# PSUM bank layout of the RWKV chunk solve: products of the two row halves assigned to banks by half

A Trainium2 kernel in raw Bass, reviewed for correctness before it was run.

## The reference

~~~python
import jax
import jax.numpy as jnp
from jax import lax
import numpy as np
D_MODEL = 1024
BATCH = 1
SEQ = 1024
DEPTH = 2
DEC_BATCH = 8
DEC_SEQ = 16
PAST_LEN = 256
CHUNK = 64
QBLOCK = 128
RMS_EPS = 1e-6
NEG_BIG = -1e30
RWKV_HEADS = 8
RWKV_HEAD_DIM = 64
RWKV_WIDTH = RWKV_HEADS * RWKV_HEAD_DIM
DECAY_LORA = 64
AAA_LORA = 64
RWKV_SHIFT_WIDTH = 3 * RWKV_WIDTH + DECAY_LORA + AAA_LORA
GN_EPS = 64e-5
MLA_HEADS = 8
MLA_NOPE = 64
MLA_ROPE = 32
MLA_V = 64
MLA_Q_LORA = 384
MLA_KV_LORA = 256
MLA_WIDTH = MLA_HEADS * MLA_V
ROPE_THETA = 10000.0
SB_HEADS = 8
SB_HEAD_DIM = 64
SB_WIDTH = SB_HEADS * SB_HEAD_DIM
N_BRANCH = 3
IN_SIZES = (RWKV_SHIFT_WIDTH, RWKV_WIDTH, MLA_Q_LORA, MLA_KV_LORA, MLA_ROPE, MLA_WIDTH,
            SB_WIDTH, SB_WIDTH, SB_WIDTH, SB_WIDTH, N_BRANCH * D_MODEL)
D_IN = (RWKV_SHIFT_WIDTH + RWKV_WIDTH + MLA_Q_LORA + MLA_KV_LORA + MLA_ROPE + MLA_WIDTH
        + 4 * SB_WIDTH + N_BRANCH * D_MODEL)
RWKV_SIZES = (RWKV_WIDTH, RWKV_WIDTH, RWKV_WIDTH, DECAY_LORA, AAA_LORA)
kernel_name = "hybrid_rwkv7_mla_stickbreaking_stream_step"
def _split(x, sizes):
    return jnp.split(x, np.cumsum(sizes)[:-1].tolist(), axis=-1)
def rms_norm(x, g, eps=RMS_EPS):
    xf = x.astype(jnp.float32)
    return xf * lax.rsqrt(jnp.mean(xf * xf, axis=-1, keepdims=True) + eps) * g.astype(jnp.float32)
def rope(x, pos):
    half = MLA_ROPE // 2
    inv = ROPE_THETA ** (-jnp.arange(half, dtype=jnp.float32) / half)
    ang = pos.astype(jnp.float32)[..., None] * inv
    cos, sin = jnp.cos(ang), jnp.sin(ang)
    x1, x2 = x[..., :half], x[..., half:]
    return jnp.concatenate([x1 * cos - x2 * sin, x1 * sin + x2 * cos], axis=-1)
def sweep_queries(fn, q, q_pos):
    T = q.shape[1]
    if T <= QBLOCK or T % QBLOCK:
        return fn(q, q_pos)
    nb = T // QBLOCK
    qb = jnp.moveaxis(q.reshape(q.shape[0], nb, QBLOCK, *q.shape[2:]), 1, 0)
    pb = q_pos.reshape(nb, QBLOCK)
    ob = lax.map(lambda args: fn(args[0], args[1]), (qb, pb))
    return jnp.moveaxis(ob, 0, 1).reshape(q.shape[0], T, *ob.shape[3:])
def chunk_softmax_attn(q, k, v, q_pos, k_pos):
    s = jnp.einsum('bqhd,bshd->bhqs', q, k).astype(jnp.float32) * (q.shape[-1] ** -0.5)
    mask = (k_pos // CHUNK)[None, :] <= (q_pos // CHUNK)[:, None]
    p = jax.nn.softmax(jnp.where(mask, s, NEG_BIG), axis=-1)
    return jnp.einsum('bhqs,bshd->bqhd', p, v.astype(jnp.float32))
def stick_breaking_attn(q, k, v, q_pos, k_pos):
    z = jnp.einsum('bqhd,bshd->bhqs', q, k).astype(jnp.float32) * (q.shape[-1] ** -0.5)
    mask = k_pos[None, :] < q_pos[:, None]
    log_1mb = jnp.where(mask, jax.nn.log_sigmoid(-z), 0.0)
    suffix = lax.cumsum(log_1mb, axis=3, reverse=True) - log_1mb
    a = jnp.where(mask, jnp.exp(jax.nn.log_sigmoid(z) + suffix), 0.0)
    return jnp.einsum('bhqs,bshd->bqhd', a, v.astype(jnp.float32))
def rwkv7_branch(p_shift, past_shift, S0, P, l):
    B, T, _ = p_shift.shape
    H, N = RWKV_HEADS, RWKV_HEAD_DIM
    prev = jnp.concatenate([past_shift.astype(p_shift.dtype), p_shift[:, :-1]], axis=1)
    xs = p_shift + (prev - p_shift) * P['rwkv_mu'][l]
    r, k, v, wd, ad = _split(xs, RWKV_SIZES)
    w_log = -jax.nn.softplus(-(P['rwkv_w0'][l] + jnp.tanh(wd) @ P['rwkv_w_up'][l])) - 0.5
    a = jax.nn.sigmoid(P['rwkv_a0'][l] + ad @ P['rwkv_a_up'][l])
    hd = lambda t: t.astype(jnp.float32).reshape(B, T, H, N)
    r, k, v, a = hd(r), hd(k), hd(v), hd(a)
    decay = jnp.exp(-jnp.exp(hd(w_log)))
    kk = k * P['rwkv_k_k'][l].reshape(H, N)
    kk = kk / jnp.maximum(jnp.sqrt(jnp.sum(kk * kk, axis=-1, keepdims=True)), 1e-12)
    k = k * (1.0 + (a - 1.0) * P['rwkv_k_a'][l].reshape(H, N))
    def step(S, inp):
        r_t, w_t, k_t, v_t, kk_t, a_t = inp
        sa = jnp.einsum('bhij,bhj->bhi', S, -kk_t)
        S = (S * w_t[:, :, None, :] + sa[..., :, None] * (kk_t * a_t)[..., None, :]
             + v_t[..., :, None] * k_t[..., None, :])
        return S, jnp.einsum('bhij,bhj->bhi', S, r_t)
    S_fin, ys = lax.scan(step, S0.astype(jnp.float32),
                         tuple(jnp.moveaxis(t, 1, 0) for t in (r, decay, k, v, kk, a)))
    y = jnp.moveaxis(ys, 0, 1)
    mu = jnp.mean(y, axis=-1, keepdims=True)
    var = jnp.mean(jnp.square(y - mu), axis=-1, keepdims=True)
    y = ((y - mu) * lax.rsqrt(var + GN_EPS)).reshape(B, T, RWKV_WIDTH) * P['rwkv_gn_g'][l] + P['rwkv_gn_b'][l]
    bonus = jnp.sum(r * k * P['rwkv_r_k'][l].reshape(H, N), axis=-1, keepdims=True) * v
    return y + bonus.reshape(B, T, RWKV_WIDTH), S_fin, p_shift[:, -1:]
def mla_branch(cq_raw, ckv_raw, kr_raw, past_ckv, past_kr, q_pos, k_pos, P, l):
    B, T, _ = cq_raw.shape
    q = (rms_norm(cq_raw, P['mla_q_norm'][l]) @ P['mla_w_uq'][l]).reshape(B, T, MLA_HEADS, MLA_NOPE + MLA_ROPE)
    q_nope = rms_norm(q[..., :MLA_NOPE], P['mla_qn_nope'][l])
    q_rope = rope(rms_norm(q[..., MLA_NOPE:], P['mla_qn_rope'][l]), q_pos[:, None])
    c_kv = rms_norm(ckv_raw, P['mla_kv_norm'][l])
    k_rope = rope(rms_norm(kr_raw, P['mla_kn_rope'][l]), q_pos)
    ckv_all = jnp.concatenate([past_ckv, c_kv], axis=1)
    kr_all = jnp.concatenate([past_kr, k_rope], axis=1)
    S = ckv_all.shape[1]
    kv = (ckv_all @ P['mla_w_ukv'][l]).reshape(B, S, MLA_HEADS, MLA_NOPE + MLA_V)
    k_nope = rms_norm(kv[..., :MLA_NOPE], P['mla_kn_nope'][l])
    v = kv[..., MLA_NOPE:]
    k = jnp.concatenate([k_nope, jnp.broadcast_to(kr_all[:, :, None, :].astype(jnp.float32),
                                                  (B, S, MLA_HEADS, MLA_ROPE))], axis=-1)
    qf = jnp.concatenate([q_nope, q_rope], axis=-1)
    o = sweep_queries(lambda qb, pb: chunk_softmax_attn(qb, k, v, pb, k_pos), qf, q_pos)
    return o.reshape(B, T, MLA_WIDTH), c_kv, k_rope
def sb_branch(q_raw, k_raw, v_raw, past_k, past_v, q_pos, k_pos):
    B, T, _ = q_raw.shape
    q = q_raw.reshape(B, T, SB_HEADS, SB_HEAD_DIM)
    k_new = k_raw.reshape(B, T, SB_HEADS, SB_HEAD_DIM)
    v_new = v_raw.reshape(B, T, SB_HEADS, SB_HEAD_DIM)
    k_all = jnp.concatenate([past_k, k_new], axis=1)
    v_all = jnp.concatenate([past_v, v_new], axis=1)
    o = sweep_queries(lambda qb, pb: stick_breaking_attn(qb, k_all, v_all, pb, k_pos), q, q_pos)
    return o.reshape(B, T, SB_WIDTH), k_new, v_new
def layer(x, c, q_pos, past, P, l):
    S0, shift0, ckv0, kr0, k0, v0 = past
    past_len = ckv0.shape[1]
    k_pos = jnp.concatenate([jnp.arange(past_len, dtype=jnp.int32), q_pos])
    mod = jax.nn.silu(c.astype(jnp.float32)) @ P['w_ada'][l] + P['b_ada'][l]
    shift, scale, gate = jnp.split(mod[:, None, :], 3, axis=-1)
    h = rms_norm(x, P['norm_g'][l]) * (1.0 + scale) + shift
    proj = h @ P['w_in'][l]
    pr, zA, cq, ckv, kr, zB, sq, sk, sv, zC, gates = _split(proj, IN_SIZES)
    yA, S1, shift1 = rwkv7_branch(pr, shift0, S0, P, l)
    yB, ckv1, kr1 = mla_branch(cq, ckv, kr, ckv0, kr0, q_pos, k_pos, P, l)
    yC, k1, v1 = sb_branch(sq, sk, sv, k0, v0, q_pos, k_pos)
    gA, gB, gC = jnp.split(jax.nn.sigmoid(gates), 3, axis=-1)
    merged = (gA * ((yA * jax.nn.silu(zA)) @ P['w_br_rwkv'][l])
              + gB * ((yB * jax.nn.silu(zB)) @ P['w_br_mla'][l])
              + gC * ((yC * jax.nn.silu(zC)) @ P['w_br_sb'][l]))
    x = x + gate * (merged @ P['w_out'][l])
    return x, (S1, shift1, ckv1, kr1, k1, v1)
def trunk(x, c, q_pos, pasts, P):
    new = []
    for l in range(DEPTH):
        x, st = layer(x, c, q_pos, pasts[l], P, l)
        new.append(st)
    stacked = [jnp.stack([st[i] for st in new], axis=0) for i in range(6)]
    return x, stacked
def setup_inputs(seed: int = 0) -> dict:
    key = jax.random.key(seed)
    ks = iter(jax.random.split(key, 48))
    f32 = jnp.float32
    def nrm(shape, scale=1.0):
        return jax.random.normal(next(ks), shape, f32) * scale
    def gain(shape):
        return 1.0 + nrm(shape, 0.05)
    D, L = D_MODEL, DEPTH
    return {
        'x_prompt': nrm((BATCH, SEQ, D)),
        'x_sample': nrm((DEC_BATCH, DEC_SEQ, D)),
        'state_rwkv_wkv': nrm((L, DEC_BATCH, RWKV_HEADS, RWKV_HEAD_DIM, RWKV_HEAD_DIM), 0.5),
        'state_rwkv_shift': nrm((L, DEC_BATCH, 1, RWKV_SHIFT_WIDTH)),
        'cache_mla_ckv': nrm((L, DEC_BATCH, PAST_LEN, MLA_KV_LORA)),
        'cache_mla_krope': nrm((L, DEC_BATCH, PAST_LEN, MLA_ROPE)),
        'cache_sb_k': nrm((L, DEC_BATCH, PAST_LEN, SB_HEADS, SB_HEAD_DIM)),
        'cache_sb_v': nrm((L, DEC_BATCH, PAST_LEN, SB_HEADS, SB_HEAD_DIM)),
        'c_prompt': nrm((BATCH, D)),
        'c_sample': nrm((DEC_BATCH, D)),
        'w_ada': nrm((L, D, 3 * D), 0.5 * D ** -0.5),
        'b_ada': nrm((L, 3 * D), 0.02),
        'norm_g': gain((L, D)),
        'w_in': nrm((L, D, D_IN), D ** -0.5),
        'rwkv_mu': jax.random.uniform(next(ks), (L, RWKV_SHIFT_WIDTH), f32),
        'rwkv_w0': nrm((L, RWKV_WIDTH), 0.5),
        'rwkv_w_up': nrm((L, DECAY_LORA, RWKV_WIDTH), 0.5 * DECAY_LORA ** -0.5),
        'rwkv_a0': nrm((L, RWKV_WIDTH), 0.5),
        'rwkv_a_up': nrm((L, AAA_LORA, RWKV_WIDTH), 0.5 * AAA_LORA ** -0.5),
        'rwkv_k_k': 0.85 + nrm((L, RWKV_WIDTH), 0.05),
        'rwkv_k_a': gain((L, RWKV_WIDTH)),
        'rwkv_r_k': nrm((L, RWKV_WIDTH), 0.1),
        'rwkv_gn_g': gain((L, RWKV_WIDTH)),
        'rwkv_gn_b': nrm((L, RWKV_WIDTH), 0.02),
        'w_br_rwkv': nrm((L, RWKV_WIDTH, D), RWKV_WIDTH ** -0.5),
        'mla_q_norm': gain((L, MLA_Q_LORA)),
        'mla_w_uq': nrm((L, MLA_Q_LORA, MLA_HEADS * (MLA_NOPE + MLA_ROPE)), MLA_Q_LORA ** -0.5),
        'mla_kv_norm': gain((L, MLA_KV_LORA)),
        'mla_w_ukv': nrm((L, MLA_KV_LORA, MLA_HEADS * (MLA_NOPE + MLA_V)), MLA_KV_LORA ** -0.5),
        'mla_qn_nope': gain((L, MLA_NOPE)),
        'mla_qn_rope': gain((L, MLA_ROPE)),
        'mla_kn_nope': gain((L, MLA_NOPE)),
        'mla_kn_rope': gain((L, MLA_ROPE)),
        'w_br_mla': nrm((L, MLA_WIDTH, D), MLA_WIDTH ** -0.5),
        'w_br_sb': nrm((L, SB_WIDTH, D), SB_WIDTH ** -0.5),
        'w_out': nrm((L, D, D), D ** -0.5),
    }
def reference(x_prompt, x_sample, state_rwkv_wkv, state_rwkv_shift, cache_mla_ckv, cache_mla_krope,
              cache_sb_k, cache_sb_v, c_prompt, c_sample, w_ada, b_ada, norm_g, w_in, rwkv_mu, rwkv_w0,
              rwkv_w_up, rwkv_a0, rwkv_a_up, rwkv_k_k, rwkv_k_a, rwkv_r_k, rwkv_gn_g, rwkv_gn_b, w_br_rwkv,
              mla_q_norm, mla_w_uq, mla_kv_norm, mla_w_ukv, mla_qn_nope, mla_qn_rope, mla_kn_nope,
              mla_kn_rope, w_br_mla, w_br_sb, w_out):
    P = dict(w_ada=w_ada, b_ada=b_ada, norm_g=norm_g, w_in=w_in, rwkv_mu=rwkv_mu, rwkv_w0=rwkv_w0,
             rwkv_w_up=rwkv_w_up, rwkv_a0=rwkv_a0, rwkv_a_up=rwkv_a_up, rwkv_k_k=rwkv_k_k,
             rwkv_k_a=rwkv_k_a, rwkv_r_k=rwkv_r_k, rwkv_gn_g=rwkv_gn_g, rwkv_gn_b=rwkv_gn_b,
             w_br_rwkv=w_br_rwkv, mla_q_norm=mla_q_norm, mla_w_uq=mla_w_uq, mla_kv_norm=mla_kv_norm,
             mla_w_ukv=mla_w_ukv, mla_qn_nope=mla_qn_nope, mla_qn_rope=mla_qn_rope,
             mla_kn_nope=mla_kn_nope, mla_kn_rope=mla_kn_rope, w_br_mla=w_br_mla, w_br_sb=w_br_sb,
             w_out=w_out)
    Bp, Tp = x_prompt.shape[0], x_prompt.shape[1]
    Bs, Ts = x_sample.shape[0], x_sample.shape[1]
    past_len = cache_mla_ckv.shape[2]
    dt = x_prompt.dtype
    empty = (jnp.zeros((Bp, RWKV_HEADS, RWKV_HEAD_DIM, RWKV_HEAD_DIM), jnp.float32),
             jnp.zeros((Bp, 1, RWKV_SHIFT_WIDTH), dt),
             jnp.zeros((Bp, 0, MLA_KV_LORA), dt),
             jnp.zeros((Bp, 0, MLA_ROPE), dt),
             jnp.zeros((Bp, 0, SB_HEADS, SB_HEAD_DIM), dt),
             jnp.zeros((Bp, 0, SB_HEADS, SB_HEAD_DIM), dt))
    pos_p = jnp.arange(Tp, dtype=jnp.int32)
    y_prompt, st_p = trunk(x_prompt, c_prompt, pos_p, [empty] * DEPTH, P)
    wkv_p, shift_p, ckv_p, krope_p, sbk_p, sbv_p = st_p
    pasts_s = [(state_rwkv_wkv[l], state_rwkv_shift[l], cache_mla_ckv[l], cache_mla_krope[l],
                cache_sb_k[l], cache_sb_v[l]) for l in range(DEPTH)]
    pos_s = past_len + jnp.arange(Ts, dtype=jnp.int32)
    y_sample, st_s = trunk(x_sample, c_sample, pos_s, pasts_s, P)
    wkv_s, shift_s, ckv_s, krope_s, sbk_s, sbv_s = st_s
    return (y_prompt, y_sample, wkv_p, shift_p, ckv_p, krope_p, sbk_p, sbv_p,
            wkv_s, shift_s, ckv_s, krope_s, sbk_s, sbv_s)
_drawn_inputs = setup_inputs
def setup_inputs(seed=0):
    import zlib
    import numpy as np
    out = dict(_drawn_inputs(seed))
    spreads = {}
    factors = {'cache_mla_ckv': 3.894,
     'cache_mla_krope': 7.368,
     'cache_sb_k': 4.172,
     'rwkv_k_k': 3.707,
     'rwkv_gn_g': 7.599,
     'rwkv_gn_b': 8.0,
     'mla_q_norm': 8.0,
     'mla_w_uq': 4.059,
     'mla_qn_nope': 8.0,
     'mla_qn_rope': 8.0,
     'mla_kn_nope': 8.0}
    for name, (base, spread) in spreads.items():
        noise = np.random.default_rng([zlib.crc32(name.encode()), seed]).standard_normal(out[name].shape)
        drawn = base * np.exp(spread * noise) if base else spread * noise
        out[name] = jnp.asarray(drawn.astype(out[name].dtype))
    for name, factor in factors.items():
        out[name] = (out[name] * factor).astype(out[name].dtype)
    return out
~~~

## The kernel before

This version passed the check below.

Parts that the change does not touch are left out, as marked.

~~~python
from contextlib import ExitStack, contextmanager
from dataclasses import dataclass
import numpy as np
import concourse.bass as bass
from concourse import mybir
ALU = mybir.AluOpType
ACT = mybir.ActivationFunctionType
AX = mybir.AxisListType
F32 = mybir.dt.float32
P = 128
D = 1024
KD = D // P
L = 2
TP = 1024
NB = 8
TS = 16
PAST = 256
T = TP + NB * TS
NT = T // P
NPT = TP // P
TG = 384
NTG = T // TG
HP = 4
RW = 1664
W0 = 512
QL, KVL, RP = 384, 256, 32
QK = 96
SK = PAST + TS
LAYERS = L
NEG = -1e30
PADW = 1 + TP + NB * (TS + 1)
G_R, G_K, G_V, G_LORA, G_ZA, G_ZB, G_SQ, G_SK, G_ZC, G_GATE = 0, 4, 8, 12, 13, 17, 21, 25, 29, 33
G_SV = G_GATE + 3 * KD
NCH = G_SV + 4
ROWS = T + NB * PAST
NRT = ROWS // P
E_HALF = float(np.exp(-0.5))
CONST_WIDTHS = [("ident", P), ("blockones", P), ("block32", P), ("sbtake", P), ("sbpass", P),
# ... lines 39 to 42 left out
CONST_AT, CONST_COLS = {}, 0
# ... lines 44 to 46 left out
CONST_RESIDENT = CONST_AT["reset"][0]
def shape_constants():
# ... lines 49 to 73 left out
    pos = np.where(t < TP, t, PAST + (t - TP) % TS).astype(np.float32)
    inv = (np.float32(10000.0) ** (-np.arange(16, dtype=np.float32) / np.float32(16))).astype(np.float32)
    ang = (inv[i % 16][:, None] * pos[None, :]).astype(np.float32)
    c["cosT"], c["sinT"] = np.cos(ang), np.sin(ang)
    take = f(np.arange(TS)[None] < row % TS)
# ... lines 79 to 88 left out
class Stages:
# ... lines 90 to 92 left out
    def stage(self, *names):
# ... lines 94 to 96 left out
        for n in names:
            sems.append(nc.alloc_semaphore(f"{n}_{self.k}", **({} if self.first is None else {"num": self.first + len(sems)})))
# ... lines 99 to 101 left out
        with ExitStack() as ctx:
            def sb(name, shape, dt=F32):
                return ctx.enter_context(nc.sbuf_tensor(f"{name}_{self.k}", shape, dt))
# ... lines 105 to 108 left out
        for s in sems:
            nc.release_semaphore(s)
def build(nc, A, O, only=None):
    with ExitStack() as ctx:
        def sbt(name, shape, dt=F32):
            return ctx.enter_context(nc.sbuf_tensor(name, shape, dt))
        S = Stages(nc)
        ps = ctx.enter_context(nc.psum_tensor("banks", [P, 8, 512], F32))
# ... lines 117 to 123 left out
        yg = nc.dram_tensor("y_gated", (3, HP, P, T), F32).ap()
        gates = nc.dram_tensor("gate_rows", (P, 2, D), F32).ap()
        zg = nc.dram_tensor("latent_gates", (HP, P, T), F32).ap()
        q_rope = nc.dram_tensor("query_rope", (2, P, T), F32).ap()
        x_copied = nc.alloc_semaphore("x_copied")
# ... lines 129 to 146 left out
def modulation(nc, S, A, l, ps, con, gates, x_state, hT):
    ident = con("ident")
    V, ACTE = nc.vector, nc.scalar
    NC, NG = 1 + NB, 3 * D // 512
# ... lines 151 to 154 left out
    with S.stage(*names) as (block, sb, (c_loaded, b_loaded, gates_stored, w0_loaded, w1_loaded, x0_loaded, x1_loaded, x2_loaded, tanh_done, silu_done, cT_ready, cT_copied,
# ... lines 156 to 159 left out
        X = sb("x_rows", [P, NT, D])
# ... lines 161 to 244 left out
                sel = con("selp") if j < 2 else con("sels")
                nc.tensor.matmul(ps[:, 3 + j, :], sel[0:NC, :], mod[:, 2 * D + 512 * (j % 2):2 * D + 512 * (j % 2) + 512],
                                 start=True, stop=True).then_inc(rows_ready, 1)
        @block.vector
        def _(dve):
            own = InOrder(dve, vec)
            def add(j):
                dve.wait_ge(mod_ready, j + 1)
                V.tensor_tensor(mod[:, 512 * j:512 * j + 512], ps[0:NC, 1 + j % 2, :], bada[:, 512 * j:512 * j + 512], ALU.add).then_inc(mod_added, 1)
            dve.wait_ge(tanh_done, 1)
            own(V.tensor_scalar(th[:, :], th[:, :], 1.0, 0.5, ALU.add, ALU.mult))
            V.tensor_tensor(c[:, :], c[:, :], th[:, :], ALU.mult).then_inc(silu_done, 1)
            dve.wait_ge(cT_ready, 1)
            V.tensor_copy(cT[:, :, :], ps[:, 0, 0:KD * NC].rearrange("p (k c) -> p k c", c=NC)).then_inc(cT_copied, 1)
            dve.wait_ge(b_loaded, 32)
            add(0)
            add(1)
            for q in range(3):
                if q >= 1:
                    add(q + 1)
                dve.wait_ge(roots_done, q + 1)
                V.reciprocal(ss[:, 3 * q:3 * q + 3], ss[:, 3 * q:3 * q + 3]).then_inc(rstd_done, 1)
                for i in range(3 * q, 3 * q + 3):
                    dve.wait_ge(x_turned, i + 1)
                    for half in range(2):
                        last = V.tensor_copy(hT[:, 4 * half:4 * half + 4, P * i:P * i + P],
                                             ps[:, 4 + 2 * (i % 2) + half, :].rearrange("p (k n) -> p k n", k=4))
                    own(last, turned_copied)
            dve.wait_ge(modT_ready, 1)
            V.tensor_copy(shiftT[:, :, :], ps[:, 0, 0:KD * NC].rearrange("p (k c) -> p k c", c=NC)).then_inc(modT_copied, 1)
            own(V.scalar_tensor_tensor(scaleT[:, :, :], ps[:, 0, KD * NC:2 * KD * NC].rearrange("p (k c) -> p k c", c=NC),
                                       1.0, g[:, :].unsqueeze(2).broadcast_to([P, KD, NC]), ALU.add, ALU.mult), modT_copied)
            dve.wait_ge(modT_copied, 2)
            for k in range(KD // 2):
                V.tensor_scalar(hT[:, k, 0:TP], hT[:, k, 0:TP], scaleT[:, k, 0:1], shiftT[:, k, 0:1], ALU.mult, ALU.add)
            new = hT[:, :, TP:T].rearrange("p k (b t) -> p k b t", t=TS)
            own(V.tensor_tensor(new, new, scaleT[:, :, 1:NC].unsqueeze(3).broadcast_to([P, KD, NB, TS]), ALU.mult))
            own(V.tensor_tensor(new, new, shiftT[:, :, 1:NC].unsqueeze(3).broadcast_to([P, KD, NB, TS]), ALU.add))
            add(4)
            add(5)
            for j in range(4):
                dve.wait_ge(rows_ready, j + 1)
                V.tensor_copy(gate[:, j // 2, 512 * (j % 2):512 * (j % 2) + 512], ps[:, 3 + j, :]).then_inc(rows_copied, 1)
def project(nc, pe, ps, banks, w, hT, ready, free, first, waits=None):
    for g in range(NTG):
        n = first + g
        if n >= len(banks):
            pe.wait_ge(free, n - len(banks) + 1)
        for k in range(KD):
            last = nc.tensor.matmul(ps[:, banks[n % len(banks)], 0:TG], w[:, k, :], hT[:, k, TG * g:TG * g + TG],
                                    start=(k == 0), stop=(k == KD - 1))
        last.then_inc(ready, 1)
def pad_parts(g):
    a = TG * g
    if a + TG <= TP:
        return [(slice(0, TG), None, slice(1 + a, 1 + a + TG))]
    return [(slice(0, TP - a), None, slice(1 + a, 1 + TP)), (slice(TP - a, TG), "s", slice(1 + TP, PADW))]
def seqs(ap):
    return ap.rearrange("p (b t) -> p b t", t=TS + 1)
def rwkv(nc, S, A, O, l, ps, con, hT, yg, zg):
    ident = con("ident")
    with ExitStack() as ctx:
        lora = ctx.enter_context(nc.sbuf_tensor("lora", [P, T], F32))
        def keep(name, shape):
            return ctx.enter_context(nc.sbuf_tensor(name, shape, F32))
        R = RwkvTiles(
            RW=[keep(f"a_r_and_w{i}", [P, NT, 6, 64]) for i in range(2)], WS=keep("w_sample", [P, P]), BK=keep("b_swapped_and_k", [P, 2, T]), vT=keep("v_transposed", [P, T]),
            bonus=[keep(f"bonus{i}", [P, T]) for i in range(2)], zs=[keep(f"silu_z{i}", [P, T]) for i in range(2)],
            pend=[keep(f"decay_of_chunk{i}", [P, TP // 64 + NB]) for i in range(2)], par=[keep(f"parameters{i}", [P, 14]) for i in range(2)],
            TM=keep("bk_and_vu_rows", [P, NT, 4, P]), SI=keep("scores_r", [P, NPT, 2, P]), SS=keep("scores_r_sample", [P, 2, 2 * P]),
            Z=keep("z_solved", [P, NT, P]), kT=keep("k_shifted", [P, T]), w=[keep(f"w_piece{i}", [P, KD, P]) for i in range(2)],
            wl=keep("w_lora", [P, P]), sh=keep("shift_in", [P, 3, NB]), S0=keep("sample_states", [P, NB * 64]), lora=lora)
        names = ("loaded", "projected", "evacuated", "shifted", "stored", "first_loaded", "vec")
        with S.stage(*names) as (block, sb, (loaded, projected, evacuated, shifted, stored, first_loaded, vec)):
            w = sb("w_lora_in", [P, KD, P])
            pad = sb("lora_padded", [P, PADW])
            d = sb("lora_difference", [P, T])
            mu = sb("lora_mu", [P, 1])
            @block.sync
            def _(sp):
                sp.dma_start(w[:, :, :], A["w_cols"][l, G_LORA]).then_inc(loaded, 16)
                sp.dma_start(mu[:, :], A["mu_lora"][l]).then_inc(loaded, 16)
                sp.dma_start(seqs(pad[:, 1 + TP:PADW])[:, :, 0], A["shift0"][l, 12], allow_slow_non_contiguous=True).then_inc(loaded, 16)
                count = load_first(sp, A, l, con, R, None, 0, first_loaded)
                sp.wait_ge(evacuated, NTG + 1)
                sp.dma_start(O["shift_p"][l, 12], pad[:, TP:TP + 1]).then_inc(stored, 16)
                sp.dma_start(O["shift_s"][l, 12], seqs(pad[:, 1 + TP:PADW])[:, :, TS], allow_slow_non_contiguous=True).then_inc(stored, 16)
                sp.wait_ge(stored, 32)
                sp.wait_ge(first_loaded, count)
            @block.tensor
            def _(pe):
                pe.wait_ge(loaded, 48)
                project(nc, pe, ps, (0, 1, 2), w, hT, projected, evacuated, 0)
            @block.scalar
            def _(act):
                for g in range(NTG):
                    act.wait_ge(projected, g + 1)
                    for a, s, b in pad_parts(g):
                        src = ps[:, g, a]
                        if s is None:
                            ins = nc.scalar.activation(pad[:, b], src, ACT.Copy)
                        else:
                            ins = nc.scalar.activation(seqs(pad[:, b])[:, :, 1:], src.rearrange("p (b t) -> p b t", t=TS), ACT.Copy)
                        ins.then_inc(evacuated, 1)
                act.wait_ge(shifted, 1)
                nc.scalar.activation(lora[0:64, :], lora[0:64, :], ACT.Tanh)
            @block.vector
            def _(dve):
                own = InOrder(dve, vec)
                own(nc.vector.memset(pad[:, 0:1], 0.0))
                own(nc.vector.memset(R.SS[:, :, :], 0.0))
                dve.wait_ge(loaded, 48)
                dve.wait_ge(evacuated, NTG + 1)
                token_shift(nc, own, pad, d, mu[:, 0:1], lora)
                nc.vector.engine_nop().then_inc(shifted, 1)
        rwkv_fused(nc, S, A, O, l, ps, con, hT, yg, zg, R, None, 0)
        for h in range(HP):
            nx = h + 1 if h + 1 < HP else None
            rwkv_solve(nc, S, A, l, ps, con, R, h, nx)
            rwkv_fused(nc, S, A, O, l, ps, con, hT, yg, zg, R, h, nx)
@dataclass
class RwkvTiles:
    RW: list
    WS: object
    BK: object
    vT: object
    bonus: list
    zs: list
    pend: list
    par: list
    TM: object
    SI: object
    SS: object
    Z: object
    kT: object
    w: list
    wl: object
    sh: object
    S0: object
    lora: object
def load_first(sp, A, l, con, R, h, nx, sem):
    n = 0
    if nx is not None:
        for dst, src in ((R.par[nx % 2][:, 0:10], A["rw_par"][l, nx]), (R.wl[:, :], A["w_lora"][l, nx]), (R.w[0][:, :, :], A["w_cols"][l, G_K + nx]),
                         (R.kT[:, :], con("reset")), (R.w[1][:, :, :], A["w_cols"][l, G_R + nx])):
            sp.dma_start(dst, src).then_inc(sem, 16)
            n += 16
        for j in range(3):
            sp.dma_start(R.sh[:, j, :], A["shift0"][l, 4 * j + nx], allow_slow_non_contiguous=True).then_inc(sem, 16)
            n += 16
    else:
        for i in range(2):
            sp.dma_start(R.w[i][:, :, :], A["w_cols"][l, G_ZB + i]).then_inc(sem, 16)
            n += 16
    if h is not None:
        sp.dma_start(R.S0[:, :], A["state0"][l, h]).then_inc(sem, 16)
        n += 16
    return n
def tile_half(ap, s):
    return ap[:, 0:TP].rearrange("p (i s n) -> p i s n", s=2, n=64)[:, :, s, :]
def half_of(rw, first, s):
    return rw[:, 0:NPT, first + 1 - s, :]
def rows_of(rw, i, first):
    return rw[:, i, first:first + 2, :].rearrange("p s n -> p (s n)")
def token_shift(nc, own, pad, d, mu, out):
    cur = [pad[:, 1:1 + TP], seqs(pad[:, 1 + TP:PADW])[:, :, 1:]]
    prev = [pad[:, 0:TP], seqs(pad[:, 1 + TP:PADW])[:, :, 0:TS]]
    dd = [d[:, 0:TP], d[:, TP:T].rearrange("p (b t) -> p b t", t=TS)]
    oo = [out[:, 0:TP], out[:, TP:T].rearrange("p (b t) -> p b t", t=TS)]
    for i in range(2):
        own(nc.vector.tensor_tensor(dd[i], prev[i], cur[i], ALU.subtract))
    for i in range(2):
        own(nc.vector.scalar_tensor_tensor(oo[i], dd[i], mu, cur[i], ALU.mult, ALU.add))
HALVES = (slice(0, 64), slice(64, P))
def rwkv_solve(nc, S, A, l, ps, con, T_, h, nx):
    ident = con("ident")
    V, mm = nc.vector, nc.tensor.matmul
    RW, BK, vT, WS = T_.RW[h % 2], T_.BK, T_.vT, T_.WS
    TM, SI, SS, Z = T_.TM, T_.SI, T_.SS, T_.Z
    names = ("rows_ready", "rows_copied", "scores_ready", "sc_masked", "masked", "akv_ready", "akv_copied", "power_ready", "power_copied",
             "e_ready", "e_added", "xg_ready", "xg_copied", "q_ready", "q_added", "w_rows", "w_ready", "w_copied", "scores_read", "first_loaded", "vec", "act_own")
    with S.stage(*names) as (block, sb, (rows_ready, rows_copied, scores_ready, sc_masked, masked, akv_ready, akv_copied, power_ready, power_copied,
                                         e_ready, e_added, xg_ready, xg_copied, q_ready, q_added, w_rows, w_ready, w_copied, scores_read, first_loaded, vec, act_own)):
        KA = [sb(f"scores_ka{s}", [P, 2, 64]) for s in range(2)]
        PW = [[sb(f"power1_{s}", [P, 2, P]) for s in range(2)], [sb("power2", [P, 2, P])] * 2, [sb("power4", [P, 2, P])] * 2]
        P8 = sb("power8", [P, 2, 64])
        ET = [sb(f"inverseT{s}", [P, 2, 64]) for s in range(2)]
        LO = [sb(f"off_diagonal{s}", [P, 2, 64]) for s in range(2)]
        RH = [sb(f"rhs{s}", [P, 2, P]) for s in range(2)]
        XG = [sb(f"x_and_g{s}", [P, 3 * P]) for s in range(2)]
        Q = sb("q", [P, 2, P])
        WP = [sb(f"w_rows{s}", [P, P]) for s in range(2)]
        X = [xg[:, 0:P].rearrange("p (h n) -> p h n", h=2) for xg in XG]
        G = [xg[:, P:3 * P].rearrange("p (h n) -> p h n", h=2) for xg in XG]
        @block.sync
        def _(sp):
            sp.wait_ge(first_loaded, load_first(sp, A, l, con, T_, h, nx, first_loaded))
        def step_bank(i):
            return 4 + 2 * (i % 2)
        def akv_bank(i, r):
            return 3
        def step(i, r, a, n):
            return ps[HALVES[r], step_bank(i), a:a + n]
        def inv(i, r, k, a, n):
            return ps[HALVES[r], step_bank(i) + 1, 2 * P * (k % 2) + a:2 * P * (k % 2) + a + n]
        out = inv
        def read_parts(i):
            return ((slice(0, P), step_bank(i)),)
        def akv_parts(i):
            return ((slice(0, P), 3),)
        def inv_parts(i, k):
            return ((slice(0, P), ps[:, step_bank(i) + 1, 2 * P * (k % 2):2 * P * (k % 2) + P]),)
        def out_parts(i, k):
            return ((slice(0, P), ps[:, step_bank(i) + 1, 2 * P * (k % 2):2 * P * (k % 2) + 2 * P]),)
        def by_head(ap):
            return ap.rearrange("p (h n) -> p h n", h=2)
        @block.tensor
        def _(pe):
            def scores(i):
                if not 0 <= i < NT:
                    return
                if i >= 1:
                    pe.wait_ge(masked, i)
                    pe.wait_ge(scores_read, i)
                for q in range(2):
                    for r in range(2):
                        tok = slice(P * i + 64 * r, P * i + 64 * r + 64)
                        a = 1 - r if q == 1 and i < NPT else r
                        for hh, hc in enumerate(HALVES):
                            mm(ps[HALVES[r], hh, P * q:P * q + P].rearrange("p (s n) -> p s n", s=2), BK[hc, q, tok], RW[hc, i, a:a + 4:3, :], start=True, stop=True)
                for r in range(2):
                    tok = slice(P * i + 64 * r, P * i + 64 * r + 64)
                    for hh, hc in enumerate(HALVES):
                        last = mm(ps[HALVES[r], hh, 2 * P:2 * P + 64], RW[hc, i, r, :], BK[hc, 0, tok], start=True, stop=True)
                last.then_inc(scores_ready, 1)
            def rows(i):
                if not 0 <= i < NT:
                    return
                if i >= 1:
                    pe.wait_ge(akv_copied, i)
                tile, turn = slice(P * i, P * i + P), nc.tensor.transpose
                first, second = slice(P * i, P * i + 64), slice(P * i + 64, P * i + P)
                turn(ps[:, 3, 0:P], rows_of(RW, i, 0), ident)
                turn(ps[:, 3, 3 * P:4 * P], vT[:, tile], ident)
                if i == NPT:
                    turn(ps[:, 3, P:2 * P], BK[:, 0, tile], ident)
                    last = turn(ps[:, 3, 2 * P:3 * P], BK[:, 1, tile], ident)
                else:
                    mm(ps[0:64, 3, P:2 * P], BK[:, 1, first], ident, start=True, stop=True)
                    mm(ps[64:P, 3, P:2 * P], BK[:, 0, second], ident, start=True, stop=True)
                    mm(ps[0:64, 3, 2 * P:3 * P], BK[:, 0, first], ident, start=True, stop=True)
                    last = mm(ps[64:P, 3, 2 * P:3 * P], BK[:, 1, second], ident, start=True, stop=True)
                last.then_inc(rows_ready, 1)
            def akv(i):
                if not 0 <= i < NT:
                    return
                pe.wait_ge(sc_masked, i + 1)
                pe.wait_ge(rows_copied, i + 1)
                for hh, hc in enumerate(HALVES):
                    for c, cc in enumerate(HALVES):
                        r = 1 - c if i < NPT else c
                        last = mm(ps[HALVES[r], akv_bank(i, r), 64 * hh:64 * hh + 64], KA[i % 2][cc, hh, :], TM[cc, i, 2, hc], start=True, stop=True)
                last.then_inc(akv_ready, 1)
            def power(i, n):
                for hh in range(2):
                    for r, rc in enumerate(HALVES):
                        m, mt = PW[n][i % 2][rc, hh, 0:64], PW[n][i % 2][rc, hh, 64:P]
                        if n < 2:
                            mm(step(i, r, P * hh, 64), mt, m, start=True, stop=True)
                        else:
                            last = mm(step(i, r, 64 * hh, 64), mt, m, start=True, stop=True)
                    for r, rc in enumerate(HALVES):
                        m, mt = PW[n][i % 2][rc, hh, 0:64], PW[n][i % 2][rc, hh, 64:P]
                        if n < 2:
                            last = mm(step(i, r, P * hh + 64, 64), m, mt, start=True, stop=True)
                last.then_inc(power_ready, 1)
            def inverse(i, k):
                for hh in range(2):
                    for r, rc in enumerate(HALVES):
                        p = P8[rc, hh, :] if k == 2 else PW[k + 1][i % 2][rc, hh, 0:64]
                        last = mm(inv(i, r, k, 64 * hh, 64), p, ET[i % 2][rc, hh, :], start=True, stop=True)
                last.then_inc(e_ready, 1)
            def turn(i, k):
                if not 0 <= i < NT:
                    return
                if k == 0:
                    pe.wait_ge(masked, i + 1)
                    if i >= 2:
                        pe.wait_ge(w_copied, i - 1)
                    power(i, 0)
                elif k <= 2:
                    pe.wait_ge(power_copied, 3 * i + k)
                    power(i, k)
                    if k == 2:
                        pe.wait_ge(e_added, 3 * i + 1)
                    inverse(i, k - 1)
                elif k == 3:
                    pe.wait_ge(power_copied, 3 * i + 3)
                    pe.wait_ge(e_added, 3 * i + 2)
                    inverse(i, 2)
                elif k == 4:
                    pe.wait_ge(e_added, 3 * i + 3)
                    pe.wait_ge(akv_copied, i + 1)
                    for hh in range(2):
                        if i < NPT:
                            for r, rc in enumerate(HALVES):
                                mm(step(i, r, 64 * hh, 64), LO[i % 2][rc, hh, :], ET[i % 2][rc, hh, :], start=True, stop=True)
                        for r, rc in enumerate(HALVES):
                            last = mm(step(i, r, P + P * hh, P), ET[i % 2][rc, hh, :], RH[i % 2][rc, hh, :], start=True, stop=True)
                    last.then_inc(xg_ready, 1)
                elif k <= 7:
                    if i == NPT:
                        return
                    if k == 5:
                        pe.wait_ge(xg_copied, i + 1)
                    else:
                        pe.wait_ge(q_added, 2 * i + k - 5)
                    for hh in range(2):
                        for r, rc in enumerate(HALVES):
                            rhs = G[i % 2][rc, hh, :] if k == 5 else Q[rc, hh, :]
                            last = mm(out(i, r, k, P * hh, P), X[i % 2][rc, hh, :], rhs, start=True, stop=True)
                    last.then_inc(q_ready, 1)
                else:
                    pe.wait_ge(w_rows, i + 1)
                    pe.wait_ge(xg_copied, i + 1)
                    nc.tensor.transpose(ps[:, step_bank(i), 0:P], WP[i % 2][:, :], ident).then_inc(w_ready, 1)
            scores(0)
            rows(0)
            for i in range(NT + 1):
                turn(i, 0)
                turn(i - 1, 5)
                scores(i + 1)
                turn(i, 1)
                turn(i - 1, 6)
                akv(i)
                turn(i, 2)
                turn(i - 1, 7)
                turn(i, 3)
                rows(i + 1)
                turn(i - 1, 8)
                turn(i, 4)
        @block.scalar
        def _(act):
            copy = nc.scalar.activation
            def rows(i):
                if not 0 <= i < NT:
                    return
                act.wait_ge(rows_ready, i + 1)
                copy(RH[i % 2][:, :, 0:64], by_head(ps[:, 3, 0:P]), ACT.Copy)
                if i < NPT:
                    copy(TM[64:P, i, 3, :], ps[64:P, 3, 3 * P:4 * P], ACT.Copy)
                copy(TM[:, i, 0:3, :].rearrange("p q n -> p (q n)"), ps[:, 3, P:4 * P], ACT.Copy).then_inc(rows_copied, 1)
            def power(i, n):
                if not 0 <= i < NT:
                    return
                act.wait_ge(power_ready, 3 * i + n + 1)
                dst, w = (PW[n + 1][0], 2 * P) if n < 2 else (P8, P)
                for rc, bank in read_parts(i):
                    last = copy(dst[rc, :, :].rearrange("p h n -> p (h n)"), ps[rc, bank, 0:w], ACT.Copy)
                last.then_inc(power_copied, 1)
            def akv(i):
                if not 0 <= i < NT:
                    return
                act.wait_ge(akv_ready, i + 1)
                for rc, bank in akv_parts(i):
                    last = copy(RH[i % 2][rc, :, 64:P], by_head(ps[rc, bank, 0:P]), ACT.Copy)
                last.then_inc(akv_copied, 1)
            def x_and_g(i):
                if not 0 <= i < NT:
                    return
                act.wait_ge(xg_ready, i + 1)
                a = 0 if i < NPT else P
                for rc, bank in read_parts(i):
                    last = copy(XG[i % 2][rc, a:3 * P], ps[rc, bank, a:3 * P], ACT.Copy)
                last.then_inc(xg_copied, 1)
            def w(i):
                if not 0 <= i < NT:
                    return
                act.wait_ge(w_ready, i + 1)
                if i == NPT:
                    copy(WS[:, :], ps[:, step_bank(i), 0:P], ACT.Copy).then_inc(w_copied, 1)
                else:
                    copy(RW[:, i, 2:6:3, :], ps[:, step_bank(i), 0:P].rearrange("p (s n) -> p s n", s=2), ACT.Copy).then_inc(w_copied, 1)
            rows(0)
            for i in range(NT + 1):
                power(i, 0)
                power(i, 1)
                akv(i)
                power(i, 2)
                w(i - 1)
                x_and_g(i)
                rows(i + 1)
        @block.vector
        def _(dve):
            own = InOrder(dve, vec)
            def bc(name):
                return con(name).unsqueeze(1).broadcast_to([P, 2, 64])
            def mask(i, k):
                if not 0 <= i < NT:
                    return
                s, low = i % 2, ps[:, 0:2, 2 * P:2 * P + 64]
                if k == 0:
                    dve.wait_ge(scores_ready, i + 1)
                    if i >= 2:
                        dve.wait_ge(akv_ready, i - 1)
                    own(V.tensor_tensor(KA[s][:, :, :], ps[:, 0:2, P:P + 64], bc("up16" if i == NPT else "up64"), ALU.mult), sc_masked)
                elif k == 1:
                    for r, rc in enumerate(HALVES):
                        src = ps[rc, 0:2, 0:2 * P].rearrange("p h (q s n) -> p h q s n", q=2, s=2)[:, :, :, 1, :]
                        if i == NPT:
                            dst = SS[rc, :, :].rearrange("p h (q n) -> p h q n", q=2)[:, :, :, 64 * r:64 * r + 64]
                        else:
                            dst = SI[rc, i, :, :].rearrange("p h (q n) -> p h q n", q=2)
                            if r == 0:
# ... lines 659 to 719 left out
FILL = [(kind, g) for kind in ("lw", "la", "k", "r", "ss", "v", "bs", "z") for g in range(NTG)]
FILL_AT = {u: n for n, u in enumerate(FILL)}
FILL_SIZE = [KD if kind in "zkrv" else 1 for kind, g in FILL]
FILL_LEAD, FILL_MID, FILL_END = 24, 1, 4
NCK = TP // 64
Y_GROUPS = ((NPT, NT), (0, 3), (3, 6), (6, NPT))
# ... lines 726 to 728 left out
GATE_FILL = [("g", n) for n in range(2 * NTG)]
GATE_LEAD, GATE_MID, GATE_END = 18, 1, 1
# ... lines 731 to 733 left out
def rwkv_fused(nc, S, A, O, l, ps, con, hT, yg, zg, R, h, nx):
    ident = con("ident")
    V, ACTE = nc.vector, nc.scalar
# ... lines 737 to 742 left out
    with S.stage(*names) as (block, sb, (w0_loaded, w1_loaded, par_done, fill_ready, free0, free1, summed, exps_done,
# ... lines 744 to 762 left out
        if scan:
            RW, TM, SI, SS, Z = R.RW[h % 2], R.TM, R.SI, R.SS, R.Z
            Y = Z
            ST = sb("state", [P, P])
            S0 = R.S0
            SN = R.S0
            SD = sb("state_decayed", [P, P])
            U = sb("u_rows_sample", [P, P])
# ... lines 771 to 819 left out
        def _(pool):
            G = nc.gpsimd
# ... lines 822 to 1139 left out
def latent_attention(nc, S, A, O, l, ps, con, hT, yg, zg, q_rope):
    ident = con("ident")
    V, mm = nc.vector, nc.tensor.matmul
    NL = QL + KVL + RP
    with ExitStack() as ctx:
        latT = ctx.enter_context(nc.sbuf_tensor("latentT", [P, 2, ROWS], F32))
        cqT = ctx.enter_context(nc.sbuf_tensor("cqT", [P, 3, T], F32))
# ... lines 1147 to 1149 left out
        with S.stage(*names) as (block, sb, (wa_loaded, wb_loaded, loaded, cached_loaded, wz0_loaded, wz1_loaded, wr_loaded, z_ready, z_sigmoid, z_made, z_stored0, z_stored1,
# ... lines 1151 to 1172 left out
            NR = len(rope)
# ... lines 1174 to 1346 left out
LA_UNITS = [("s", 0, 0), ("s", 0, 1)] + [("p", i, hh) for i in reversed(range(NPT)) for hh in range(2)]
LA_PREP = [("past", c) for c in range(NB)] + [("tile", i) for i in reversed(range(NT))]
LA_VALUES = [(NT + 4 * q, 4) for q in range(4)] + [(6, 3), (3, 3), (0, 3)]
LA_VALUE_STEPS = (3, 5, 7, 9, 11, 14, len(LA_UNITS) + 1)
LA_SPLIT = 5 * P
def latent_pairs(nc, S, A, O, l, ps, con, latT, cqT, yg, zg, q_rope):
# ... lines 1353 to 1355 left out
    NU, NK = len(LA_UNITS), PAST + P
    units = [(h, *unit) for h in range(HP) for unit in LA_UNITS]
    U = len(units)
# ... lines 1359 to 1372 left out
    START = sum(f[3] < 0 for f in fills)
# ... lines 1374 to 1402 left out
    with S.stage(*names) as (block, sb, (once_loaded, w0_loaded, w1_loaded, qa_loaded, qb_loaded, gate0_loaded, gate1_loaded,
# ... lines 1404 to 1408 left out
        K = [sb(f"keysT{hh}", [QK, ROWS]) for hh in range(2)]
        Q = [sb(f"queriesT{hh}", [QK, T]) for hh in range(2)]
        VR = sb("values", [P, NRT, P])
        QS = [sb(f"queries_by_sequence{hh}", [QK, NB, 32]) for hh in range(2)]
        E = [sb(f"exponentials{i}", [P, TP]) for i in range(3)]
        ET = sb("exponentialsT", [P, 4, 2, 4, P])
# ... lines 1415 to 1419 left out
        OT = sb("mla_outT", [P, T])
        ZS = [sb(f"mla_gate{i}", [P, T]) for i in range(2)]
# ... lines 1422 to 1754 left out
SB_FILL_STEPS = [u for u in range(2 + 2 * NPT) if u % 3 != 2]
SB_UNITS = [("s", 0, 0), ("s", 0, 1)] + [("p", i, hh) for i in range(NPT) for hh in range(2)]
SB_UNITS_LAST = SB_UNITS[:2] + [("p", i, hh) for i in reversed(range(NPT)) for hh in range(2)]
def stick_breaking(nc, S, A, O, l, ps, con, hT, yg):
    ident = con("ident")
    V, Copy, mm = nc.vector, ACT.Copy, nc.tensor.matmul
    NU, NK = len(SB_UNITS), PAST + P
    OUT, FB = 6, 7
# ... lines 1763 to 1790 left out
    with S.stage(*names) as (block, sb, (w0_loaded, w1_loaded, w2_loaded, kc_loaded, vc_loaded, fill_ready, free4, free5, free7, zeroed, spread,
# ... lines 1792 to 1796 left out
        Q = [sb(f"sb_queriesT{i}", [P, T]) for i in range(2)]
        K = [sb(f"sb_keysT{i}", [P, T]) for i in range(2)]
        VR = [sb(f"sb_values{i}", [P, NT, P]) for i in range(2)]
        ZS = [sb(f"sb_gate{i}", [P, T]) for i in range(2)]
        OT = [sb(f"sb_outT{i}", [P, T]) for i in range(2)]
        zraw = sb("sb_gate_raw", [P, T])
        QS = sb("sb_queries_by_sequence", [P, NB, 32])
        KC = sb("sb_cached_keysT", [P, NB * PAST])
        VC = sb("sb_cached_values", [P, NB * PAST // P, P])
        B = [sb(f"take{i}", [P, TP]) for i in range(3)]
        G = [sb(f"pass{i}", [P, TP]) for i in range(3)]
        left = sb("left", [P, TP + 1])
        WT = sb("weightsT", [P, 4, 2, 4, P])
# ... lines 1810 to 2087 left out
THALF = T // 2
TQ = T // 4
def merge(nc, S, A, l, ps, con, hT, yg, gates, x_tile):
# ... lines 2091 to 2094 left out
    with S.stage(*names) as (block, sb, (y0_loaded, y1_loaded, wg0_loaded, wg1_loaded, wb0_loaded, wb1_loaded, gate_sums, branch_sums, y_sums, h_sums,
                                         products, kept, tanh_done, added, quarter_read, merged, w_out0_loaded, w_out1_loaded, gate_loaded,
                                         x0_moved, x1_moved, x2_moved, x3_moved, updates, update_read, updated, vec, pool_own)):
        M = sb("mergedT", [P, KD, T])
        Y = [sb(f"y_branch{i}", [P, HP, THALF]) for i in range(2)]
        YS = [sb(f"y_sums{i}", [P, 3, HP // 2, TQ]) for i in range(2)]
        HS = sb("h_sums", [P, 3, KD // 2, TQ])
# ... lines 2102 to 2115 left out
        NU, PER_Y = len(units), KD // 2
# ... lines 2117 to 2158 left out
        def _(pool):
            own = InOrder(pool, pool_own)
            G = nc.gpsimd
# ... lines 2162 to 2323 left out
def lay_out(i):
# ... lines 2325 to 2350 left out
    two = lambda x, n: np.tile(x, (1, n))
# ... lines 2352 to 2365 left out
OUT_SHAPES = {
# ... lines 2367 to 2383 left out
def kernel(**inputs):
# ... lines 2385 to 2388 left out
    A = {n: nc.dram_tensor("in_" + n, v.shape, F32, kind="ExternalInput").ap() for n, v in arrays.items()}
    O = {n: nc.dram_tensor("out_" + n, s, F32, kind="ExternalOutput").ap() for n, s in OUT_SHAPES.items()}
# ... lines 2391 to 2394 left out
~~~

## The change

In `rwkv_solve` the two 64-row halves of a tile are independent 64x64 problems that sit in different row tiles of the PE array. The new layout gives each half its own PSUM bank: half `r` uses `step_bank(i) + r` for powers, inverse updates, right-hand sides and outer products, and bank `2 + r` for the `akv` product. Within one tile, 64-row matmuls of different row tiles then never target one bank. The `*_parts` helpers return one region per half, so evacuations run as two 64-partition instructions under the same semaphore counts.

~~~diff
--- before.py
+++ after.py
@@ -441,22 +441,23 @@
             sp.wait_ge(first_loaded, load_first(sp, A, l, con, T_, h, nx, first_loaded))
         def step_bank(i):
             return 4 + 2 * (i % 2)
         def akv_bank(i, r):
-            return 3
+            return 2 + r
         def step(i, r, a, n):
-            return ps[HALVES[r], step_bank(i), a:a + n]
+            return ps[HALVES[r], step_bank(i) + r, a:a + n]
         def inv(i, r, k, a, n):
-            return ps[HALVES[r], step_bank(i) + 1, 2 * P * (k % 2) + a:2 * P * (k % 2) + a + n]
-        out = inv
+            return ps[HALVES[r], step_bank(i) + r, 2 * P + P * (k % 2) + a:2 * P + P * (k % 2) + a + n]
+        def out(i, r, k, a, n):
+            return ps[HALVES[r], step_bank(i) + r, 2 * P * (k % 2) + a:2 * P * (k % 2) + a + n]
         def read_parts(i):
-            return ((slice(0, P), step_bank(i)),)
+            return tuple((rc, step_bank(i) + r) for r, rc in enumerate(HALVES))
         def akv_parts(i):
-            return ((slice(0, P), 3),)
+            return tuple((rc, 2 + r) for r, rc in enumerate(HALVES))
         def inv_parts(i, k):
-            return ((slice(0, P), ps[:, step_bank(i) + 1, 2 * P * (k % 2):2 * P * (k % 2) + P]),)
+            return tuple((rc, inv(i, r, k, 0, P)) for r, rc in enumerate(HALVES))
         def out_parts(i, k):
-            return ((slice(0, P), ps[:, step_bank(i) + 1, 2 * P * (k % 2):2 * P * (k % 2) + 2 * P]),)
+            return tuple((rc, out(i, r, k, 0, 2 * P)) for r, rc in enumerate(HALVES))
         def by_head(ap):
             return ap.rearrange("p (h n) -> p h n", h=2)
         @block.tensor
         def _(pe):
~~~

## The check

The check is the build for the chip, then a run in the instruction-level simulator with its race detector on. The run must end, and the outputs must be finite and agree with the reference within bounds. The ways it can end:

A. it passes
B. a data race: two accesses to the same memory (SBUF, PSUM or DRAM) that nothing orders, a PSUM bank conflict among them
C. a semaphore race: a wait that different increments can meet, or an increment or clear that is not ordered with a wait and can change what the wait sees
D. deadlock or hang: instructions wait on each other for ever, whether the build finds the cycle, the simulator stops, or the run times out
E. NaN or inf turns up in an output or on the way
F. wrong values: finite, but they differ from the reference by more than the check allows
G. a read of memory that was never written or still holds another tile's data, or an access out of bounds
H. the build refuses the kernel: no space, an operand or instruction that the hardware rules do not allow, or a check of the builder such as low-precision accumulation
I. the chip stops the program with an error

## The review, before the run

**Columns within a bank.** With b = 4 or 6, half `r` of a tile now lives in bank b+r on partitions `HALVES[r]`.
- Powers 0 and 1 write columns 0–255, and power 2 writes 0–127.
- `inv` writes 256–383 for even k and 384–511 for k = 1.
- `turn(i, 4)` writes 0–383.
- `out` writes 256–511 at k = 5 and 7, and 0–255 at k = 6.
- The final transpose writes bank b, columns 0–127, on all partitions.

Nothing passes column 512. Every range that is read was written: `x_and_g` reads 0–383, or 128–383 for the sample tile.

**Reuse by address.** `turn(i, 4)` overwrites inverse columns 256–383 only after `pe.wait_ge(e_added, 3 * i + 3)`. `out` at k = 5 waits on `xg_copied`, and k = 6 and 7 wait on `q_added`. Tile i+2 starts after `pe.wait_ge(w_copied, i - 1)` evaluated at its own index. No byte overlap is visible without an order.

**akv.** Bank 2 has no other visible use in this stage. Bank 3 is still serialized: `akv(i)` waits on `rows_copied`, and `rows(i+1)` waits on `akv_copied`. This is safe.

**Counts.** The visible ACT loops assign `last` and increment once after the loop, so `power_copied`, `akv_copied` and `xg_copied` keep their totals. An increment on the later ACT copy covers the earlier one, as the old `rows` copies already relied on. The DVE consumers of `inv_parts` and `out_parts` are not shown. They must increment once per call and not once per part.

**Accumulate bits.** Every matmul here uses `start=True, stop=True`, so nothing accumulates and cleared bits do no harm.

**Bank ownership between engines.** This place deserves the least trust. Before the change, bank b held only what ACT reads (powers, x and G, w), and bank b+1 held only what DVE reads (inverse, out). Each PE write to a bank followed the full read of that bank's previous contents. The PE could therefore fill b+1 while ACT drained b.

The new layout puts both kinds of product in the same bank and the same quadrants, and no wait was added. Take tile 0, k = 1:
- The PE runs `power(i, 1)` into banks 4 and 5, columns 0–255, and its last matmul increments `power_ready` to 2.
- ACT, waiting at `act.wait_ge(power_ready, 3 * i + n + 1)`, starts copying bank 4 partitions 0–63, then bank 5 partitions 64–127.
- The PE goes straight on to `inverse(i, k - 1)`, which writes columns 256–383 of those same banks and partitions.

The only wait before that inverse is `power_copied >= 3*i + 1`, which belongs to the previous power. Nothing orders the ACT read of power 1 against the PE write of inverse 0.

DVE's read of inverse 0 is likewise unordered with ACT's read of power 1. At k = 2, `inverse(i, 1)` waits on `e_added` but not on the ACT read of power 2. The pattern repeats for nine tiles in each head.

The columns are disjoint, so a byte-only detector would stay silent. The Trainium skill's PSUM page says a collision is decided by bank and 32-partition quadrant, disjoint columns included, and that the hardware does not arbitrate. All bank use visible in the old solve was serialized per bank, so the earlier pass is no evidence that such sharing is tolerated.

**Other.** Engine order on PE, ACT and DVE is unchanged, so no new wait cycle appears. Start partitions 0 and 64 are legal. Arithmetic is unchanged.

Chances: A 24, B 67, C 2, D 1, E 1, F 2, G 1, H 1, I 1.

Forecast: B.

## The result

The version failed with a data race.

~~~text
PsumBankConflict: PSUM bank conflict (core 0): Activation READ(banks) and the earlier PE WRITE(banks) both use PSUM bank 4, partitions 0-31, and nothing orders them: the earlier instruction is PE instruction #329 and engine Activation is only synchronized with PE instructions through #326. Two engines may not access one 2048-byte PSUM bank within the same 32-partition quadrant at the same time, reads included and whether or not their bytes overlap (here partitions 0-63 on PE and 0-63 on Activation): the bank is one single-ported RAM per partition and the hardware does not arbitrate. On trn2 the NEFF runs to completion and NRT reports TRAINIUM_NC_ERROR_TYPE_PSUM_COLLISION (NRT_EXEC_COMPLETED_WITH_ERR, code 1004), a colliding read can return corrupted data and a colliding Activation or DVE write is mostly dropped; measured for every pairing of a PE write, an Activation read or write and a DVE read or write in one block, clean across quadrants and across banks. Order the two with a semaphore wait, or put them on different banks. (neuron-cc's scheduler fences such pairs, in a pass concourse does not run; Tile serializes the accesses to each PSUM bank.)
Prior Instruction I-1122 :  PE Matmult out=[dt.float32@banks_set+2368:[[4096, 64], [1, 64]]] in=[dt.float32@inverseT0_5_set+64:[[128, 64], [1, 64]], dt.float32@power2_5_set+128:[[256, 64], [1, 64]]] start_tensor_calc=True stop_tensor_calc=True tile_size=(64, 64) tile_position=(0, 0) 
Current Instruction I-1900 : ACT Activation wait:S[power_ready_5]>=2 out=[dt.float32@power4_5_set:[[256, 64], [1, 256]]] in=[dt.float32@banks_set+2048:[[4096, 64], [1, 256]], 0, 1, 0] func=ActivationFunctionType.Copy 
~~~

## The repair

A later version passed the same check. Against the failing version:

~~~diff
--- before.py
+++ after.py
@@ -440,21 +440,20 @@
         def _(sp):
             sp.wait_ge(first_loaded, load_first(sp, A, l, con, T_, h, nx, first_loaded))
         def step_bank(i):
             return 4 + 2 * (i % 2)
         def akv_bank(i, r):
             return 2 + r
         def step(i, r, a, n):
             return ps[HALVES[r], step_bank(i) + r, a:a + n]
         def inv(i, r, k, a, n):
-            return ps[HALVES[r], step_bank(i) + r, 2 * P + P * (k % 2) + a:2 * P + P * (k % 2) + a + n]
-        def out(i, r, k, a, n):
-            return ps[HALVES[r], step_bank(i) + r, 2 * P * (k % 2) + a:2 * P * (k % 2) + a + n]
+            return ps[HALVES[r], step_bank(i) + 1 - r, 2 * P * (k % 2) + a:2 * P * (k % 2) + a + n]
+        out = inv
         def read_parts(i):
             return tuple((rc, step_bank(i) + r) for r, rc in enumerate(HALVES))
         def akv_parts(i):
             return tuple((rc, 2 + r) for r, rc in enumerate(HALVES))
         def inv_parts(i, k):
             return tuple((rc, inv(i, r, k, 0, P)) for r, rc in enumerate(HALVES))
         def out_parts(i, k):
             return tuple((rc, out(i, r, k, 0, 2 * P)) for r, rc in enumerate(HALVES))
         def by_head(ap):
@@ -515,19 +514,19 @@
                         else:
                             last = mm(step(i, r, 64 * hh, 64), mt, m, start=True, stop=True)
                     for r, rc in enumerate(HALVES):
                         m, mt = PW[n][i % 2][rc, hh, 0:64], PW[n][i % 2][rc, hh, 64:P]
                         if n < 2:
                             last = mm(step(i, r, P * hh + 64, 64), m, mt, start=True, stop=True)
                 last.then_inc(power_ready, 1)
             def inverse(i, k):
                 for hh in range(2):
-                    for r, rc in enumerate(HALVES):
+                    for r, rc in ((1, HALVES[1]), (0, HALVES[0])):
                         p = P8[rc, hh, :] if k == 2 else PW[k + 1][i % 2][rc, hh, 0:64]
                         last = mm(inv(i, r, k, 64 * hh, 64), p, ET[i % 2][rc, hh, :], start=True, stop=True)
                 last.then_inc(e_ready, 1)
             def turn(i, k):
                 if not 0 <= i < NT:
                     return
                 if k == 0:
                     pe.wait_ge(masked, i + 1)
                     if i >= 2:
@@ -555,19 +554,19 @@
                     last.then_inc(xg_ready, 1)
                 elif k <= 7:
                     if i == NPT:
                         return
                     if k == 5:
                         pe.wait_ge(xg_copied, i + 1)
                     else:
                         pe.wait_ge(q_added, 2 * i + k - 5)
                     for hh in range(2):
-                        for r, rc in enumerate(HALVES):
+                        for r, rc in ((1, HALVES[1]), (0, HALVES[0])):
                             rhs = G[i % 2][rc, hh, :] if k == 5 else Q[rc, hh, :]
                             last = mm(out(i, r, k, P * hh, P), X[i % 2][rc, hh, :], rhs, start=True, stop=True)
                     last.then_inc(q_ready, 1)
                 else:
                     pe.wait_ge(w_rows, i + 1)
                     pe.wait_ge(xg_copied, i + 1)
                     nc.tensor.transpose(ps[:, step_bank(i), 0:P], WP[i % 2][:, :], ident).then_inc(w_ready, 1)
             scores(0)
             rows(0)
~~~

## Which parts matter

Each of these was run through the same check:

- only the part of the repair at lines 449 to 451 (from `return ps[HALVES[r], step_bank(i) + r, 2 * P + P * (k % 2) + a:2 * P +`) of the failing version: passed the check
- only the part of the repair at lines 524 to 524 (from `for r, rc in enumerate(HALVES):`) of the failing version: failed with a data race, as before
- only the part of the repair at lines 564 to 564 (from `for r, rc in enumerate(HALVES):`) of the failing version: failed with a data race, as before

## Why

**The lines.** The fault comes from two lines that now name the same bank:
- `return ps[HALVES[r], step_bank(i) + r, a:a + n]` in `step`
- `return ps[HALVES[r], step_bank(i) + r, 2 * P + P * (k % 2) + a:2 * P + P * (k % 2) + a + n]` in `inv`

For a given half, the powers and the inverse products share bank and partitions and differ only in columns. Before the change, `step` used `step_bank(i)` and `inv` used `step_bank(i) + 1`. ACT could then drain one bank while PE filled the other. The change added no wait to replace that separation.

**Decoding the message.** One row of `banks` is 8 × 512 = 4096 elements.
- The prior PE output starts at 2368 = 4·512 + 320, which is bank 4, column 320, partitions 0–63. In `inv`, 2P + 64·hh = 320 gives hh = 1 with even k and r = 0. The operands `inverseT0` at +64 and `power2` at +128 are `ET[0]` and `PW[1]` for hh = 1, so k = 0 in `PW[k + 1]`.
- The current ACT instruction reads from 2048, which is bank 4, columns 0–255, partitions 0–63, and writes `power4`. Its wait `power_ready>=2` is `3 * i + n + 1` with i = 0 and n = 1.

**Order of events, tile 0.**
1. In `turn(0, 1)` PE waits for `power_copied` ≥ 1 and issues `power(0, 1)`. The last matmul raises `power_ready` to 2.
2. PE goes straight on to `inverse(0, 0)`. In this branch of `turn`, the extra `e_added` wait applies at k = 2 and not at k = 1.
3. ACT, released by `power_ready` ≥ 2, reads bank 4.

The PE numbers fit. If #326 is the last matmul of `power(0, 1)`, the four of `inverse(0, 0)` are #327 to #330, and #329 is the one with hh = 1, r = 0. ACT's wait covers PE through #326 only.

**What the repair does.** The decisive lines put `inv` in `step_bank(i) + 1 - r` and restore `out = inv`. With b = `step_bank(i)`:

| | partitions 0–63 | partitions 64–127 |
|---|---|---|
| bank b | `step`, r = 0 | `inv`/`out`, r = 1 |
| bank b+1 | `inv`/`out`, r = 0 | `step`, r = 1 |

Step products and inverse products no longer meet in one bank × quadrant. The run with only these lines (449 to 451) passed. This is a cure, because the two accesses now fall on different banks within the same quadrants.

The two reversed loops, `for r, rc in ((1, HALVES[1]), (0, HALVES[0])):`, are not needed for the check. Each run alone failed with the same race. In the repaired layout the first makes PE alternate between the two banks from power to inverse, but what either gains is not shown. The per-half `step`, the `akv` banks and the split evacuations all stay in the passing version, so none of them had to change.

**Not settled.** The message names one conflict. By the printed code, PE's write of `power(0, 2)` also precedes its wait for `e_added`, so it may conflict with DVE's read of the first inverse. The DVE reading code is left out and no run reports that pair. Keeping the failing layout and adding `power_copied` waits before each `inverse` would be another route. It is not run, and it might leave the DVE pairs open.

## On a chip

Yes, it could do harm. The Trainium skill's PSUM page reports that a TensorE write meeting a ScalarE read in one bank × quadrant raises `PSUM_COLLISION` even at disjoint columns, and that the reader mostly gets wrong data. Whether the two overlap in time in this kernel on a chip is not shown, but PE runs on into the inverse just as ACT is released to read.

## The review in hindsight

The review was right, and it named the exact pair that the tool reported. The deciding step was to ask which engine drained each bank before the change ("bank b held only what ACT reads ... and bank b+1 held only what DVE reads") and then to walk tile 0 at k = 1. It found that "The only wait before that inverse is `power_copied >= 3*i + 1`, which belongs to the previous power." The message's `power_ready_5` wait of 2 and the bank 4 write at column 320 are that same event.

It also treated disjoint columns as no protection and did not read the earlier pass as proof that sharing is tolerated.

One small weakness is the sentence "DVE's read of inverse 0 is likewise unordered with ACT's read of power 1". It rests on DVE code that is left out, so it was a likely inference rather than something checked. The forecast did not depend on it.

## What to carry to other kernels

When a change moves PSUM products between banks, list for each bank × 32-partition quadrant which engine writes it and which reads it, before and after. Two products with different reader engines that were kept apart by bank need an order between their accesses once they share a bank × quadrant, even at disjoint columns. Swapping the banks for the other partition half can restore the separation without adding a wait, as the passing part here shows.
